# A change to a kernel

A Trainium2 kernel in raw Bass. Each change is traced through the code before it is run; then its result is given, and at the end why.

## The inputs

From the reference program:

~~~python
D_MODEL = 2048
BATCH = 1
SEQ = 256
DEPTH = 1
GLA_HEADS = 4
GLA_DK = (D_MODEL // 2) // GLA_HEADS
GLA_DV = D_MODEL // GLA_HEADS
GLA_GATE_RANK = 16
GLA_GATE_NORMALIZER = 16.0
GLA_CHUNK = 64
MLA_HEADS = 16
MLA_Q_RANK = D_MODEL // 4
MLA_KV_RANK = 512
MLA_NOPE = 128
MLA_ROPE = 64
MLA_V = 128
ROPE_THETA = 10000.0
Q_BLOCK = 128
FFN_HIDDEN = ((8 * D_MODEL // 3 + 255) // 256) * 256
NORM_EPS = 1e-6
N_MOD = 6
IN_WIDTHS = (GLA_HEADS * GLA_DK, GLA_HEADS * GLA_DK, GLA_HEADS * GLA_DV, GLA_HEADS * GLA_DV,
             GLA_GATE_RANK, MLA_Q_RANK, MLA_KV_RANK, MLA_ROPE, D_MODEL, D_MODEL)
IN_TOTAL = sum(IN_WIDTHS)
DEPTH_2 = 2
MEM_LEN = 256
HEAD_DIM = 128
MIX_W = D_MODEL
MEM_HEADS = 4
MEM_W = MEM_HEADS * HEAD_DIM
POOL_W = MIX_W - MEM_W
POOL_WINDOWS = (2, 4, 8, 16)
POOL_GROUPS = len(POOL_WINDOWS)
POOL_GC = POOL_W // POOL_GROUPS
NSA_W = MIX_W - MEM_W
NSA_HEADS = NSA_W // HEAD_DIM
NSA_KV_HEADS = 4
NSA_GROUP = NSA_HEADS // NSA_KV_HEADS
CMP_LEN = 32
def setup_inputs(seed=0):
    out = dict(first_inputs(seed))
    for name, value in second_inputs(seed + 1).items():
        if name != "x":
            out[name + "_2"] = value
    return out
def setup_inputs(seed=0):
    import zlib
    import numpy as np
    out = dict(_drawn_inputs(seed))
    spreads = {}
    factors = {'norm_mix_g': 8.0,
     'gla_onorm_g': 8.0,
     'mla_q_norm_g': 8.0,
     'mla_kv_norm_g': 8.0,
     'norm_ffn_g': 8.0,
     'mem_norm_g_2': 8.0,
     'a_pool_scale_2': 2.737,
     'kv_norm_g_2': 8.0,
     'cmp_pe_2': 4.339}
    for name, (base, spread) in spreads.items():
        noise = np.random.default_rng([zlib.crc32(name.encode()), seed]).standard_normal(out[name].shape)
        drawn = base * np.exp(spread * noise) if base else spread * noise
        out[name] = __import__('jax').numpy.asarray(drawn.astype(out[name].dtype))
    for name, factor in factors.items():
        out[name] = (out[name] * factor).astype(out[name].dtype)
    return out
~~~

## The kernel

This version passes the check below. Parts that the changes do not touch are left out, as marked.

~~~python
import math
from contextlib import ExitStack
import numpy as np
import concourse.bass as bass
from concourse import mybir
F32 = mybir.dt.float32
F32R = mybir.dt.float32r
I32 = mybir.dt.int32
ALU = mybir.AluOpType
ACT = mybir.ActivationFunctionType
AX = mybir.AxisListType
P = 128
S = 256
TT = S // P
D = 2048
DC = D // P
NT = 512
BLK = NT // P
EPS = 1e-6
GLA_H, GLA_DK, GLA_DV, RANK = 4, 256, 512, 16
LEVELS = 7
MLA_H, NOPE, ROPE, QR, KVR = 16, 128, 64, 512, 512
HALF_H = MLA_H // 2
FFN = 5632
FFN_PARTS = (6, 5)
MEM_H, HD = 4, 128
POOL_W, POOL_G, POOL_GC = 1536, 4, 384
NSA_H, NSA_G = 12, 4
CMP_LEN, CMP_STRIDE, CMP_HID = 32, 16, 256
NCMP = (S - CMP_LEN) // CMP_STRIDE + 1
# ... lines 31 to 52 left out
VECTORS = {}
# ... lines 54 to 65 left out
        at, w = CONST[name]
# ... lines 67 to 94 left out
class Product:
    def __init__(self, name, tiles, kp, kc=4, width=NT, split=True, mode="T", dmas=1, rider=0, late=False, across=False, flat=False):
        self.name, self.tiles, self.kp, self.kc, self.width = name, tiles, kp, kc, width
        self.split, self.mode, self.dmas, self.rider = split, mode, dmas, rider
        self.slots = kp + (kp // rider if rider else 0)
        for b in (2, 4):
            if (b * kp) % 4 == 0 and tiles % b == 0:
                break
        self.body, self.turns = (b, tiles // b) if tiles % b == 0 and (b * kp) % 4 == 0 else (tiles, 1)
        if late or flat:
            self.body, self.turns = tiles, 1
        self.order = [(tb, q) for tb in range(self.body) for q in range(kp)]
        if late:
            first = [(tb, q) for tb in range(2) for q in range(kp - 1)] + [(0, kp - 1), (1, kp - 1)]
            self.order = first + self.order[2 * kp:]
        if across:
            self.order = [(tb, q) for q in range(kp) for tb in range(tiles)]
# ... lines 112 to 117 stand in the diff
    return 1024 // STRIPS[s][1]
AHEAD_OF_ALL = [(0, 0)]
AFTER = {"mem_k0": [[(0, 1)], [(0, 2)], [(0, 3)], [(0, 4)]],
         "mem_v0": [[(0, 5)], [(0, 6)], [(0, 7)], [(1, 0), (1, 1)]],
# ... lines 122 to 136 left out
PRODUCTS += [Product("mla_wo", 4, 4, mode="N", rider=2, flat=True), Product("w_out", 4, 4, mode="N", flat=True)]
for _h, _n in enumerate(FFN_PARTS):
    PRODUCTS += [Product(f"ffn_in{_h}", 2 * _n, 4, mode="N", flat=True, rider=0 if _h else 4), Product(f"ffn_down{_h}", 4, _n, mode="N")]
PRODUCTS += [Product("pool_u", 3, 4), Product("pool_zu", 3, 4), Product("pool_qm", 1, 4), Product("pool_zm", 1, 4),
# ... lines 141 to 149 stand in the diff
             Product("nsa_zq", 3, 4), Product("nsa_qm", 1, 4), Product("nsa_zm", 1, 4),
             Product("nsa_out", 4, 4, mode="N", late=True)]
LAST_BY_HALVES = {"w_out": 1, "nsa_out": 2}
# ... lines 153 to 156 left out
G = {}
# ... lines 158 to 160 left out
USED = []
# ... lines 162 to 164 left out
def into_ring(kind, dmas, freed=1):
# ... lines 166 to 174 left out
_p = _s = _t = _d = 0
_a = STRIP_TILES
for _at in AHEAD_OF_ALL:
    strip_into_ring(*_at)
# ... lines 179 to 185 stand in the diff
        into_ring("ada" if _ada else "split" if _g.split else "plain", 1 if _ada else _g.dmas)
        for _at in AFTER[_g.name][_k] if _g.name in AFTER else ():
            strip_into_ring(*_at)
# ... lines 189 to 201 stand in the diff
    _g.precut = len(CUT_IN_NORM[_g.name][1]) if _g.name in CUT_IN_NORM else CUT_EARLY.get(_g.name, int(_g.first_ahead))
    G[_g.name] = _g
ADA_TILES = _a
class Norm:
    def __init__(self, name, n, split=True, sums="pairs", turns=False, tmp=False):
        self.name, self.n, self.split, self.sums, self.turns, self.tmp = name, n, split, sums, turns, tmp
# ... lines 208 to 212 left out
N = {}
_a = _c = _k = _m = _pl = _tm = _tu = _di = 0
for _g in NORMS:
    _g.k, _g.a0, _g.m0, _g.c0, _g.plain0, _g.tmp0, _g.turn0, _g.diag0 = _k, _a, _m, _c, _pl, _tm, _tu, _di
# ... lines 217 to 224 left out
    N[_g.name] = _g
# ... lines 226 to 234 left out
for _g in PRODUCTS:
    if _g.name in STEPS:
# ... lines 237 to 239 left out
class Steps:
    def __init__(self, eng, sem):
        self.eng, self.sem, self.n = eng, sem, 0
    def wait(self, ins):
        self.n += 1
        ins.then_inc(self.sem, 1)
        self.eng.wait_ge(self.sem, self.n)
def program(nc, A, out):
    with ExitStack() as ctx:
        def sem(name):
            return ctx.enter_context(nc.semaphore(name))
        base = (nc.sbuf_base + 63) // 64 * 64
        arena = ctx.enter_context(nc.sbuf_tensor("arena", [P, (nc.sbuf_usable_end - base - 64) // 4], F32))
        KB = 1024
        RAW, WHI, WLO, XB, HB, OB, BIG, SMALL = (k * KB for k in (0, 32, 48, 64, 80, 112, 144, 192))
# ... lines 255 to 262 stand in the diff
        o_hi = at("o_hi", OB, [P, DC, S], F32R)
        o_lo = at("o_lo", OB + 16 * KB, [P, DC, S], F32R)
        mem_rows = at("mem_rows", OB + 16 * KB, [P, TT, D])
# ... lines 266 to 330 left out
        kc = at("kc", BIG, [P, NSA_G, S])
        vc = at("vc", BIG + 4 * KB, [P, NSA_G, S])
        ks = at("ks", BIG + 8 * KB, [P, NSA_G, S])
        vs = at("vs", BIG + 12 * KB, [P, TT, NT])
        kw = at("kw", BIG + 16 * KB, [P, NSA_G, S])
# ... lines 336 to 346 stand in the diff
        small = [SMALL]
        def keep(name, shape, dt=F32):
            off = small[0]
# ... lines 350 to 377 left out
        tile_ps = [ctx.enter_context(nc.psum_tensor(f"tile_ps{i}", [P, 1024], F32)) for i in range(2)]
        misc_ps = [ctx.enter_context(nc.psum_tensor(f"misc_ps{i}", [P, 1024], F32)) for i in range(2)]
        bank = [misc_ps[i // 2][:, (i % 2) * 512:(i % 2 + 1) * 512] for i in range(4)]
# ... lines 381 to 384 left out
        def vec(name, i=0, n=1):
            a, _ = VECTORS[name]
            return cols[:, a + i:a + i + n]
        ident, ones = cst("ident"), cst("ones")
# ... lines 389 to 391 left out
        SCRATCH, SOURCE, DEST, GAIN = {}, {}, {}, {}
# ... lines 393 to 414 left out
        landed = [sem(f"landed{i}") for i in range(4)]
        cut_hi = sem("cut_hi")
        cut_lo = sem("cut_lo")
        piece_done = sem("piece_done")
# ... lines 419 to 453 left out
        gl_red, gl_o, gl_out = sem("gl_red"), sem("gl_o"), sem("gl_out")
        la_hi, la_lo, gla_rounded = sem("la_hi"), sem("la_lo"), sem("gla_rounded")
        ld_x_again = sem("ld_x_again")
# ... lines 457 to 463 stand in the diff
            return w.rearrange("(c p) n -> p c n", p=P)
        w_in = rows(A["w_in"][0])
        ada_w, w_out = rows(A["ada_w"][0]), rows(A["w_out"][0])
# ... lines 467 to 476 left out
        def ffn_cols(part):
            first = sum(FFN_PARTS[:part]) * NT
# ... lines 479 to 488 left out
        SRC = {"mem_k0": plain(mem_kv[0], 0), "mem_v0": plain(mem_kv[0], NT),
# ... lines 490 to 506 left out
        for n_, name in enumerate(("nsa_kc", "nsa_vc", "nsa_ks", "nsa_vs", "nsa_kw", "nsa_vw")):
# ... lines 508 to 516 left out
        def turns(eng, g, peel=False):
# ... lines 518 to 523 left out
        def do_next(steps):
            for do in steps:
                if do:
                    do()
                return
# ... lines 529 to 533 left out
        def in_groups(steps, sizes):
            at_ = [sum(sizes[:k]) for k in range(len(sizes))]
# ... lines 536 to 558 left out
        def placed(at_):
            return [at_.get(k) for k in range(max(at_) + 1)]
# ... lines 561 to 573 left out
        def tile_is_done(eng, g, i, tb):
            eng.wait_ge(piece_done, g.p0 + g.done_at[tb] + per(i, g.body * g.kp))
# ... lines 576 to 591 left out
        def strip_sums(s, n):
            base_ = bank[(3, 2, 3)[s]]
            part, b = n // (STRIPS[s][1] // P), n % (STRIPS[s][1] // P)
            at_ = part * DC + STRIPS[s][0] // P + b
            return base_[:, at_:at_ + 1]
        def psum_tile(g, tb):
            return tile_ps[(g.t0 + tb) % 2], taken[(g.t0 + tb) % 2]
        def pair_unit(h, tt, nk, scores, v, apart=1, **rest):
# ... lines 600 to 621 left out
        def nsa_units():
# ... lines 623 to 625 left out
            for h in range(0, NSA_H, 2):
                for tt in range(TT):
# ... lines 628 to 630 left out
                    at_ = slice(tt * NCMP, (tt + 1) * NCMP)
# ... lines 632 to 635 left out
                    for b, (k, v) in enumerate(((ks, vs), (kw, vw))):
                        units.append(pair_unit(
                            h, tt, nk, lambda h: [(nsa_q[:, h, q], k[:, group(h), 0:nk])],
                            lambda h: [v[:, j, gv(h)] for j in range(tt + 1)],
                            add=cst("causal")[:, 2 * P - nk:2 * P], gate=gate(1 + b), first=False, last=b == 1, **rest))
# ... lines 641 to 652 left out
        def _(sp):
            x_in, mem_in = A["x"][0], A["mem_2"][0]
            sp.dma_start(c_row[:], A["c"].rearrange("a (r p) -> (a r) p", p=P)).then_inc(ld_c, 16)
            sp.dma_start(const[:], A["const"]).then_inc(ld_const, 16)
            for tt in range(TT):
                sp.dma_start(mem_rows[:, tt], mem_in[tt * P:(tt + 1) * P]).then_inc(ld_mem[tt], 16)
            def free_slot(g, i, r):
# ... lines 660 to 667 stand in the diff
                    elif now:
                        sp.wait_ge(s_, BEFORE[kind][r - 3])
            def load_ada(g, i, tb, q):
                a, e, r = ada_place(g, tb, q)
                col = bass.ds(per(i, g.ada_tiles(g.body) * NT) + a * NT, NT)
                sp.dma_start(w_raw[r % 4][:].rearrange("p (c n) -> p c n", c=4),
                             ada_w[:, 4 * e:4 * e + 4, col]).then_inc(landed[r % 4], 16)
            def load_strip(s, n):
                r, (c0, w), nc_ = STRIP_RING[s, n], STRIPS[s], strip_chunks(s)
                if r >= 4:
                    free_slot(G["mem_k0"], 0, r)
                dst = w_raw[r % 4][:].rearrange("p (c a n) -> p c a n", c=nc_, a=2)
# ... lines 680 to 685 stand in the diff
                    for e, (tb, q) in enumerate(g.order):
                        free_slot(g, i, ring(g, tb, q))
                        slot = ring(g, tb, q) % 4
                        src = SRC[name](i, tb, g, q)
                        dst = w_raw[slot][:, 0:g.kc * g.width].rearrange("p (c n) -> p c n", c=g.kc)
                        parts = [(dst, src)]
                        if len(src.shape) == 4:
                            dst = dst.rearrange("p c (h e) -> p c h e", h=src.shape[2])
                            parts = [(dst[:, c], src[:, c]) for c in range(g.kc)]
                        elif name == "mla_kr":
                            parts = [(dst[:, :, k * ROPE:(k + 1) * ROPE], src) for k in range(2)]
                        assert len(parts) == g.dmas
                        for d_, s_ in parts:
                            sp.dma_start(d_, s_).then_inc(landed[slot], 16)
# ... lines 700 to 702 left out
                        if name in AFTER:
                            for s, n in AFTER[name][e]:
                                load_strip(s, n)
                            if name == "mem_k0" and e == 3:
                                sp.dma_start(x[:], x_in.rearrange("(t p) d -> p t d", p=P)).then_inc(ld_x, 16)
# ... lines 708 to 713 left out
            sp.wait_ge(piece_done, G["mem_v1"].p1)
            sp.dma_start(gk_w[0:RANK, :], A["gla_gk_w"][0]).then_inc(ld_gk, 16)
            sp.dma_start(gk_w[RANK:RANK + 1, :], A["gla_gk_b"]).then_inc(ld_gk, 16)
            load("gla_k")
            sp.dma_start(gla_const[:].rearrange("p a b c -> p (a b c)"), A["gla_const"]).then_inc(ld_gla, 16)
# ... lines 719 to 721 left out
            for hf in range(2):
                for name in ("mla_qn", "mla_qr", "mla_k", "mla_v"):
                    load(f"{name}{hf}")
            for name in ("mla_wo", "w_out", "ffn_in0", "ffn_down0", "ffn_in1", "ffn_down1",
# ... lines 726 to 733 stand in the diff
                tt, half = k // 2, k % 2
                sp.wait_ge(out_ready[half], tt + 1)
                cs = slice(half * (D // 2), (half + 1) * (D // 2))
                sp.dma_start(out[0, tt * P:(tt + 1) * P, cs], out_rows[:, tt, cs]).then_inc(st_out, 16)
            sp.wait_ge(st_out, 64)
            sp.wait_ge(st_mkv, 64)
        @block.gpsimd
        def _(pool):
            def mem_kv_load(i, after):
                pool.wait_ge(piece_done, G[after].p1)
# ... lines 744 to 754 left out
            def gate_to_row(i, part, mods):
# ... lines 756 to 759 left out
                if i == 0:
                    pool.wait_ge(piece_done, G["mla_wo"].p1)
# ... lines 762 to 767 left out
            pool.wait_ge(piece_done, G["gla_g"].p1)
# ... lines 769 to 771 left out
            pool.wait_ge(sw_turned, sum(FFN_PARTS))
            final_to_part(0)
            final_to_part(1)
            for tb in (2, 3):
                pool.wait_ge(row_gained, tb - 1)
                final_to_part(tb)
# ... lines 778 to 783 stand in the diff
        @block.tensor
        def _(pe):
            def mm(o, l, r, start, stop):
                return nc.tensor.matmul(o, l, r, start=start, stop=stop, skip_group_check=True)
            def product(name, x_hi, x_lo=None, ready=(), chunk_ready=None, between=(), peel=False):
                g, between = G[name], iter(between)
                for s_, v_ in ready:
                    pe.wait_ge(s_, v_)
                for i in turns(pe, g, peel):
                    for e_, (tb, q) in enumerate(g.order):
                        ps, tk = psum_tile(g, tb)
                        use = (g.t0 + tb) // 2
                        if use and q == 0:
                            pe.wait_ge(tk, use + per(i, g.body // 2))
                        if g.split:
                            s_ = g.s0 + e_
                            pe.wait_ge(cut_lo, s_ + 1 + per(i, g.body * g.kp))
                            slots = [w_hi[s_ % 2], w_lo[s_ % 2]]
                            passes = [(0, x_hi), (1, x_hi), (0, x_lo)]
                        else:
                            r = ring(g, tb, q)
                            pe.wait_ge(landed[r % 4], LANDED[r] + per(i, 16 * g.body * g.slots // 4))
                            slots, passes = [w_raw[r % 4]], [(0, x_hi)] + ([(0, x_lo)] if x_lo else [])
# ... lines 807 to 820 left out
                        for c in range(0 if by_halves else g.kc):
                            k = q * g.kc + c
                            begin, end = k == 0, k == g.kp * g.kc - 1
                            if tb == 0 and chunk_ready and (not peel or isinstance(i, int)):
                                for s_, v_ in chunk_ready(k):
                                    pe.wait_ge(s_, v_)
                            for a, (wi, xx) in enumerate(passes):
                                first, final = begin and a == 0, end and a == len(passes) - 1
                                xk = xx(tb, k)
                                if g.mode == "T":
                                    n = xk.shape[-1]
                                    pad = 1 if n == 1 else S
                                    for b in range((g.width + P - 1) // P):
                                        m = min(P, g.width - b * P)
                                        last = mm(ps[0:m, b * pad:b * pad + n], w[wi][:, c, b * P:b * P + m], xk,
                                                  first and (b * pad) % 512 == 0, final)
                                elif g.mode == "N":
# ... lines 838 to 845 stand in the diff
                                                  xk[:, gg * NCMP:(gg + 1) * NCMP], w[wi][:, c, :],
                                                  first and gg == 0, final)
                        last.then_inc(piece_done, 1)
# ... lines 849 to 854 stand in the diff
                pe.wait_ge(ada_done, 4 * (d + 1) + per(i, 4 * n))
                if d:
                    pe.wait_ge(ada_read, d + per(i, n))
# ... lines 858 to 867 left out
            def of(t, c0=0):
                return lambda tb, k: t[:, c0 + k, :]
# ... lines 870 to 916 left out
            def attention_steps(name, values=None):
                us, u0, f0 = UNITS[name], U0[name], FIN0[name]
                n, fins = len(us), [f0]
                def unit_step(s_):
                    if s_ + 1 < n:
                        e_ = s_ + 1
# ... lines 923 to 1103 left out
            for hf in range(2):
# ... lines 1105 to 1107 left out
                turn = rotations(f"mla_q{hf}", cst("rot_mla"), [mla_qr[:, c, :] for c in range(BLK)], f"mla_qr{hf}")
# ... lines 1109 to 1180 left out
                return [(taken[t % 2], t // 2 + 1)] if k % 3 == 0 else []
            product("pool_out", *o, chunk_ready=pooled_or_mem,
                    between=placed({**{k: do for k, do in enumerate([lambda: (mem_a_ready(), mem_a[0]())] + mem_a[1:])},
# ... lines 1184 to 1202 stand in the diff
            product("cmp_k2", of(hidden), ready=[(hid_ready, 1)])
            product("cmp_v2", of(hidden, 2))
            all_taken(pe, G["nsa_gl"])
# ... lines 1206 to 1213 left out
            in_zq, in_qm, in_zm, rest = nsa_woven(attention_steps("nsa"))
# ... lines 1215 to 1229 left out
        def _(act):
            own = Steps(act, act_step)
# ... lines 1232 to 1249 left out
            def cut(g, i, s_, p, r):
                act.wait_ge(landed[r % 4], LANDED[r] + per(i, 16 * g.body * g.slots // 4))
                if s_ >= 2:
                    act.wait_ge(piece_done, SPLIT_AT[s_ + i * g.body * g.kp - 2] + 1)
                for hf in halves(s_):
                    f(w_hi[s_ % 2][:, hf], w_raw[r % 4][:, hf], ACT.Copy).then_inc(cut_hi, 1)
# ... lines 1256 to 1262 left out
            held = []
            def let_go(cuts=None):
                while held and (cuts is None or held[0][0] <= cuts):
                    held.pop(0)[1]()
            def product(name, take=None, between=(), hold=False, later=()):
                g, between = G[name], iter(between)
                if g.split and not g.precut:
                    cut_first(g, 0)
                for i in range(g.turns):
                    for tb in range(g.body):
                        if g.split:
                            first = g.done_at[tb - 1] + 1 if tb else 1
                            for e in range(first, g.done_at[tb] + 1):
                                done = i == 0 and e < g.precut
                                if not done and not (e == g.body * g.kp and i == g.turns - 1 and not g.ahead):
                                    cut(g, i, g.s0 + e, g.p0 + e, ring_of(g, e))
                                let_go(e - first)
                                do_next(between)
                        let_go()
                        if take:
# ... lines 1283 to 1288 stand in the diff
                ps, tk = psum_tile(g, tb)
                tile_is_done(act, g, i, tb)
                take(i, tb, g, ps, tk)
            def copy_to(dst, func=ACT.Copy, scale=1.0, pre=()):
                def take(i, tb, g, ps, tk):
                    for s_, v_ in pre:
                        if tb == 0:
                            act.wait_ge(s_, v_)
                    d = dst(i, tb, g)
                    n = int(np.prod(d.shape[1:]))
                    src = ps[0:d.shape[0], 0:n]
                    if len(d.shape) == 3:
                        src = src.rearrange("p (a b) -> p a b", a=d.shape[1])
                    elif len(d.shape) == 4:
                        src = src.rearrange("p (a b c) -> p a b c", a=d.shape[1], b=d.shape[2])
                    f(d, src, func, scale=scale).then_inc(tk, 1)
                return take
            def chunks(t):
                return lambda i, tb, g: t[:, bass.ds(per(i, g.body * BLK) + tb * BLK, BLK), :]
# ... lines 1308 to 1332 left out
            def apply(name):
                n = N[name]
                cut_in_norm(name, -1)
                if n.split:
                    hi = DEST[name][0]
# ... lines 1338 to 1533 left out
            def latent_rows(name):
                n, dst = N[name], latent[name]
                def take(i, tb, g, ps, tk):
                    for tt in range(TT):
                        act.wait_ge(nm_sq, n.a0 + tt)
                        f(sq_out[:], ps[:, tt * NT:(tt + 1) * NT], ACT.Square, accum_out=row_var[:, tt:tt + 1]).then_inc(nm_sq, 1)
                    act.wait_ge(nm_var, n.k + 1)
                    f(row_rs[:, 0:TT], row_var[:, 0:TT], ACT.Sqrt).then_inc(nm_std, 1)
                    act.wait_ge(lat_root, 1 + (name == "ckv"))
                    act.wait_ge(piece_done, G["gla_wo"].p1)
                    for tt in range(TT):
                        last = f(dst[:, tt, :], ps[:, tt * NT:(tt + 1) * NT], ACT.Copy, scale=row_rs[:, tt:tt + 1])
                    last.then_inc(tk, 1)
                return take
            def latent_high(name):
                act.wait_ge(lat_turned, 1 + (name == "ckv"))
                hi = DEST[name][0]
# ... lines 1551 to 1566 left out
            def merged_high(tb):
                act.wait_ge(wo_turned, tb + 1)
                f(h_hi[:, BLK * tb:BLK * tb + BLK, :], misc_ps[0][:].rearrange("p (a b) -> p a b", a=BLK),
                  ACT.Copy).then_inc(wo_high, 1)
# ... lines 1571 to 1574 left out
            def silu_gate(part):
                def take(i, tb, g, ps, tk):
                    if tb % 2:
                        return
                    n = pairs_before(part) + tb // 2
                    if n:
                        act.wait_ge(sw_turned, n)
                    f(o_tmp[:, 0, :], ps[:], ACT.Silu).then_inc(tk, 1)
                return take
# ... lines 1584 to 1590 stand in the diff
            def spread_out(k):
                act.wait_ge(rs_spread, k + 1)
                f(rstd[:], bank[2][:, 0:S], ACT.Copy).then_inc(rs_ready, 1)
            def silu_tile(z):
                def later(tb, g):
# ... lines 1596 to 1598 left out
                    f(d, d, ACT.Silu).then_inc(z_gate, 1)
                return later
            def scaled_rows(dst):
                def take(i, tb, g, ps, tk):
                    for tt in range(TT):
                        last = f(dst[:, tt, :], ps[:, tt * NT:(tt + 1) * NT], ACT.Copy, scale=row_rs[:, tt:tt + 1])
                    last.then_inc(tk, 1)
                return take
# ... lines 1607 to 1632 left out
            def z_high(n_):
                act.wait_ge(zp_sum, n_ + 1)
                f(z_hi[n_][:], z_pe[:], ACT.Copy).then_inc(zp_hi, 1)
            product("nsa_ks", between=[None, None, None, lambda: z_high(0)])
            product("nsa_vs", scaled_rows(vs), between=[None, None, None, lambda: z_high(1)])
            def scale_x(tb):
                if tb >= 2:
                    act.wait_ge(row_turned, 2 * BLK + tb - 1)
                for tt in range(TT):
                    last = f(x_scaled[tb % 2][:, tt, :], x[:, tt, tb * NT:(tb + 1) * NT], ACT.Copy, scale=row_rs[:, tt:tt + 1])
                last.then_inc(xs_ready, 1)
            def nsa_high(tb):
# ... lines 1645 to 1660 stand in the diff
            product("cmp_k2", copy_to(lambda i, tb, g: k_cmp[:, :]))
            product("cmp_v2", copy_to(lambda i, tb, g: v_cmp[:, :]))
            in_zq, in_qm, in_zm, rest = nsa_woven(attention_steps("nsa"))
            product("nsa_zq", copy_to(chunks(silu_z), ACT.Silu), between=[None] * 4 + in_zq)
# ... lines 1665 to 1669 left out
        def _(dve):
            v = nc.vector
            own = Steps(dve, dve_step)
            def f32(t):
                return t.bitcast(F32)
            def cut(g, i, s_, p, r):
                for e, hf in enumerate(halves(s_)):
                    dve.wait_ge(cut_hi, 2 * s_ + e + 1 + per(i, 2 * g.body * g.kp))
                    ins = v.tensor_tensor(w_lo[s_ % 2][:, hf], w_raw[r % 4][:, hf], f32(w_hi[s_ % 2][:, hf]), ALU.subtract)
                ins.then_inc(cut_lo, 1)
# ... lines 1680 to 1688 left out
            held = []
            def let_go():
                while held:
                    held.pop(0)()
            def product(name, take=None, between=(), hold=False):
# ... lines 1694 to 1696 left out
                for i in range(g.turns):
                    for tb in range(g.body):
                        if g.split:
                            first = g.done_at[tb - 1] + 1 if tb else 1
                            for e in range(first, g.done_at[tb] + 1):
# ... lines 1702 to 1709 left out
                                if e == first:
                                    let_go()
                                do_next(between)
# ... lines 1713 to 1718 stand in the diff
            def read_ada(d):
                if d < ada_reads[0]:
                    return
# ... lines 1722 to 1724 left out
                v.tensor_reduce(mod[:, BLK * a:BLK * a + BLK], in_chunks(bank[3]), AX.X, ALU.add).then_inc(ada_read, 1)
            def ada_piece(g, i, tb, q):
# ... lines 1727 to 1730 left out
                dve.wait_ge(landed[r % 4], LANDED[r] + per(i, 16 * g.body * g.slots // 4))
# ... lines 1732 to 1735 left out
                for c in range(4):
# ... lines 1737 to 1739 left out
                    else:
# ... lines 1741 to 1744 left out
                        ins = v.scalar_tensor_tensor(acc, w[:, c, :], c_act[:, k:k + 1], acc, ALU.mult, ALU.add)
# ... lines 1746 to 1749 left out
            def strip_piece(s, n):
# ... lines 1751 to 1756 left out
                for c in range(nc_):
# ... lines 1758 to 1760 left out
                    else:
                        dve.wait_ge(strip_step, ops + c)
                        ins = v.scalar_tensor_tensor(acc, w[:, c, :], c_act[:, k:k + 1], acc, ALU.mult, ALU.add)
# ... lines 1764 to 1837 left out
            def apply(name, between=(), before={}):
# ... lines 1839 to 1851 left out
                for c in range(n.n + 1):
                    if c in before:
                        before[c]()
                    if c < n.n:
# ... lines 1856 to 1859 left out
                        if shift is None and n.turns:
                            ins = v.scalar_tensor_tensor(tmp[:, c % 2, :], turned_chunk(name, c), gain[:, c:c + 1], rstd[:],
# ... lines 1862 to 1894 left out
            def turn_key_heads(name, t, j):
                if j == 0:
                    all_taken(dve, G[name])
                turn_heads(t[0:32, 2 * j:2 * j + 2, :])
# ... lines 1899 to 1925 left out
                            z_tile = G["nsa_zq"].t0 + (u["chunk"] + u["apart"]) // BLK
# ... lines 1927 to 2233 left out
            def residual_low(name, tb):
                n = N[name]
                for c in range(BLK):
                    k = BLK * tb + c
                    if c % 2 == 0:
                        dve.wait_ge(nm_hi, n.c0 + k + 2)
                    src = misc_ps[tb % 2 if name == "nsa" else 0]
                    v.scalar_tensor_tensor(h_lo[:, k, :], src[:, c * S:(c + 1) * S], GAIN[name][:, k:k + 1],
                                           f32(h_hi[:, k, :]), ALU.mult, ALU.subtract).then_inc(nm_lo, 1)
            def by_root(dst, norms):
                def take(i, tb, g, ps, tk):
                    tile_is_done(dve, g, i, tb)
                    dve.wait_ge(rs_ready, norms)
                    v.tensor_tensor(dst(tb), in_chunks(ps[:]), rstd[:].unsqueeze(1).broadcast_to([P, BLK, S]),
                                    ALU.mult).then_inc(tk, 1)
                return take
            def four(t):
                return lambda tb: t[:, BLK * tb:BLK * tb + BLK, :]
            def pair_low(part, j):
                dve.wait_ge(sw_high, pairs_before(part) + j + 1)
                at_ = slice(BLK * j, BLK * j + BLK)
# ... lines 2255 to 2277 left out
            def centre(g_):
# ... lines 2279 to 2283 left out
                ins = v.scalar_tensor_tensor(run_b[:, cs, :], s_[:, cs, :], 0.5 ** (g_ + 1), u_t[:, cs, :],
# ... lines 2285 to 2296 left out
            def pool_take(i, tb, g, ps, tk):
# ... lines 2298 to 2302 left out
                for c in range(3):
                    cc = 3 * tb + c
                    ins = v.scalar_tensor_tensor(t[:, c, :], ps[:, c * S:(c + 1) * S], vec("a_pool_scale_2", cc),
# ... lines 2306 to 2315 left out
            def z_sum(n_, a):
                if a == 0:
                    if n_:
                        dve.wait_ge(zp_ready, n_)
                    all_taken(dve, G[("nsa_kc", "nsa_vc")[n_]])
                z = (kc, vc)[n_][:].rearrange("p g (n b) -> p b g n", b=CMP_STRIDE)[:, :, :, a:a + NCMP]
                for gg in range(NSA_G):
                    pe_ = vec("cmp_pe_2", n_ * CMP_LEN + 16 * a, 16).unsqueeze(2).broadcast_to([P, 16, NCMP])
                    ins = v.tensor_tensor(z_pe[:, 16 * a:16 * a + 16, gg * NCMP:(gg + 1) * NCMP], z[:, :, gg, :],
                                          pe_, ALU.add)
                if a:
                    ins.then_inc(zp_sum, 1)
            def z_low(n_):
                dve.wait_ge(zp_hi, n_ + 1)
                v.tensor_tensor(z_lo[n_][:], z_pe[:], f32(z_hi[n_][:]), ALU.subtract).then_inc(zp_ready, 1)
            product("nsa_kc", by_root(four(kc), 2), hold=True,
                    between=placed({0: lambda: residual_low("kv", 3), 2: lambda: row_roots(N["kv"])}))
# ... lines 2333 to 2343 stand in the diff
            product("nsa_gl")
            cut_first(G["nsa_zq"], 0)
            product("cmp_k2")
            product("cmp_v2")
            def gates_out():
                dve.wait_ge(gates_turned, 1)
                v.tensor_copy(gates[:], bank[3][:, 0:TT * 3 * NSA_H].rearrange("p (a b) -> p a b", a=TT)).then_inc(gates_ready, 1)
            in_zq, in_qm, in_zm, rest = nsa_woven(attention_steps("nsa"))
# ... lines 2352 to 2376 left out
~~~

## The check

Each version is built for the chip and then run in the instruction-level simulator with its race detector on. The run must end, and the outputs must be finite and agree with the reference within bounds. A version can fail by a data race, a semaphore race, a deadlock, NaN or inf, wrong values, a read of memory that it has not written, or a refusal by the build. The simulator fills memory that was never written with NaN and refuses most reads of bytes that still belong to an earlier tile.

## Change 1, to the kernel above

~~~diff
--- before.py
+++ after.py
@@ -112,6 +112,21 @@
         self.done_at = [self.order.index((tb, kp - 1)) + 1 for tb in range(self.body)]
     def ada_tiles(self, n):
         return n // self.rider if self.rider else 0
+class Pair:
+    def __init__(self, name, parts, turn):
+        self.name, self.parts, self.turn = name, parts, turn
+        self.split, self.rider, self.turns, self.dmas = True, 0, 1, 1
+        self.tiles = self.body = len(parts)
+        self.kp = self.slots = sum(p.kp for p in parts) // len(parts)
+        n, self.pieces = [0] * len(parts), []
+        for k in turn:
+            self.pieces.append((parts[k], n[k]))
+            n[k] += 1
+            if n[k] == parts[k].kp:
+                parts[k].done_at = [len(self.pieces)]
+        assert n == [p.kp for p in parts]
+    def ada_tiles(self, n):
+        return 0
 STRIPS = ((0, 512), (512, 1024), (1536, 512))
 STRIP_TILES = 8
 def strip_chunks(s):
@@ -141,9 +156,10 @@
              Product("pool_w", 4, 1, kc=3, width=POOL_GC), Product("pool_out", 4, 4, mode="N", late=True),
              Product("nsa_kc", 1, 4), Product("nsa_vc", 1, 4),
              Product("nsa_ks", 1, 4), Product("nsa_vs", 1, 4, mode="N"),
-             Product("nsa_kw", 1, 4), Product("nsa_vw", 1, 4, mode="N"),
-             Product("cmp_k1", 1, 4, kc=8, width=CMP_HID, mode="R"),
-             Product("cmp_v1", 1, 4, kc=8, width=CMP_HID, mode="R"),
+             Pair("kw_and_k1", (Product("nsa_kw", 1, 4), Product("cmp_k1", 1, 4, kc=8, width=CMP_HID, mode="R")),
+                  (0, 1, 0, 1, 0, 1, 1, 0)),
+             Pair("vw_and_v1", (Product("nsa_vw", 1, 4, mode="N"), Product("cmp_v1", 1, 4, kc=8, width=CMP_HID, mode="R")),
+                  (0, 1, 0, 1, 0, 1, 1, 0)),
              Product("nsa_q", 3, 4), Product("nsa_gl", 1, 1, kc=16, width=P),
              Product("cmp_k2", 1, 1, kc=2, width=HD, split=False),
              Product("cmp_v2", 1, 1, kc=2, width=HD, split=False, mode="C"),
@@ -179,7 +195,8 @@
 for _i, _g in enumerate(PRODUCTS):
     _g.r0, _g.p0, _g.s0, _g.t0, _g.a0, _g.d0 = len(LANDED), _p, _s, _t, _a, _d
     _g.at = []
-    for _k in range(_g.tiles * _g.slots):
+    _pair = isinstance(_g, Pair)
+    for _k in range(len(_g.pieces) if _pair else _g.tiles * _g.slots):
         _ada = _g.rider > 0 and _k % (_g.rider + 1) == _g.rider
         if not _ada:
             _g.at.append(len(LANDED))
@@ -189,13 +206,16 @@
     _g.at.append(len(LANDED))
     if _g.split:
         SPLIT_AT += range(_p, _p + _g.tiles * _g.kp)
-        USED += [_g.kc * _g.width] * (_g.tiles * _g.kp)
+        USED += [_q.kc * _q.width for _q, _ in _g.pieces] if _pair else [_g.kc * _g.width] * (_g.tiles * _g.kp)
     _p += _g.tiles * _g.kp
     _s += _g.tiles * _g.kp * _g.split
     _t += _g.tiles
     _a += _g.ada_tiles(_g.tiles)
     _d += _g.ada_tiles(_g.tiles)
     _g.p1, _g.t1 = _p, _t
+    for _k, _q in enumerate(_g.parts if _pair else ()):
+        _q.p0, _q.p1, _q.t0, _q.t1 = _g.p0, _p, _g.t0 + _k, _g.t0 + _k + 1
+        G[_q.name] = _q
     _next = PRODUCTS[_i + 1] if _i + 1 < len(PRODUCTS) else None
     _g.ahead = bool(_g.split and _next and _next.split and (_g.turns == 1 or _next.dmas == 1))
     _g.first_ahead = _i > 0 and PRODUCTS[_i - 1].ahead
@@ -255,8 +275,8 @@
         def at(name, off, shape, dt=F32):
             return nc.alloc_sbuf_tensor_at(name, shape, dt, offset=base + off)
         w_raw = [at(f"w_raw{i}", RAW + 8 * KB * i, [P, 2048]) for i in range(4)]
-        w_hi = [at(f"w_hi{i}", WHI + 8 * KB * i, [P, 2048], F32R) for i in range(2)]
-        w_lo = [at(f"w_lo{i}", WLO + 8 * KB * i, [P, 2048], F32R) for i in range(2)]
+        w_cut = at("w_cut", WHI, [P, 2, 2, 2048], F32R)
+        w_hi, w_lo = ([w_cut[:, part, i, :] for i in range(2)] for part in range(2))
         x = at("x", XB, [P, TT, D])
         h_hi = at("h_hi", HB, [P, DC, S], F32R)
         h_lo = at("h_lo", HB + 16 * KB, [P, DC, S], F32R)
@@ -336,11 +356,10 @@
         vw = at("vw", BIG + 20 * KB, [P, TT, NT])
         nsa_q = at("nsa_q", BIG + 24 * KB, [P, NSA_H, S])
         z_pe = at("z_pe", OB, [P, CMP_LEN, NSA_G * NCMP])
-        z_hi = [at(f"z_hi{i}", BIG + (24, 40)[i] * KB, [P, CMP_LEN, NSA_G * NCMP], F32R) for i in range(2)]
-        z_lo = [at("z_lo0", BIG + 32 * KB, [P, CMP_LEN, NSA_G * NCMP], F32R),
-                at("z_lo1", OB + 16 * KB, [P, CMP_LEN, NSA_G * NCMP], F32R)]
+        z_both = [at("z_both0", BIG + 24 * KB, [P, CMP_LEN, P], F32R), at("z_both1", OB + 16 * KB, [P, CMP_LEN, P], F32R)]
+        z_hi, z_lo = ([t[:, :, 64 * k:64 * k + NSA_G * NCMP] for t in z_both] for k in range(2))
         hidden = at("hidden", OB + 8 * KB, [P, 4, NSA_G * NCMP])
-        hid_rows = at("hid_rows", OB + 24 * KB, [NSA_G * NCMP, 2, CMP_HID])
+        hid_rows = at("hid_rows", BIG + 40 * KB, [P, 2, CMP_HID])
         gate_rows = at("gate_rows", OB + 26 * KB, [3 * NSA_H, S])
         v_cmp = at("v_cmp", OB + 30 * KB, [NCMP, NSA_G * HD])
         out_rows = at("out_rows", BIG + 16 * KB, [P, TT, D])
@@ -457,7 +476,7 @@
         at_s, at_masked, at_max, at_exp = sem("at_s"), sem("at_masked"), sem("at_max"), sem("at_exp")
         at_p, at_t, at_pt, at_o, at_fin = (sem(f"at_{n}") for n in ("p", "t", "pt", "o", "fin"))
         pl_t, pl_hi, pl_lo = sem("pl_t"), sem("pl_hi"), sem("pl_lo")
-        zp_sum, zp_hi, zp_ready = sem("zp_sum"), sem("zp_hi"), sem("zp_ready")
+        zp_sum, zp_hi, zp_ready, zp_pad = sem("zp_sum"), sem("zp_hi"), sem("zp_ready"), sem("zp_pad")
         hid_turned, hid_ready = sem("hid_turned"), sem("hid_ready")
         gates_turned, gates_ready = sem("gates_turned"), sem("gates_ready")
         def rows(w):
@@ -660,8 +679,8 @@
                 for kind, s_, n in (("split", cut_lo, g.body * g.kp * g.split),
                                     ("plain", piece_done, g.body * g.kp), ("ada", ada_done, 4 * g.ada_tiles(g.body)),
                                     ("strip", strip_step, 0)):
-                    r1 = r + g.body * g.slots
                     now = r >= 4 and KIND[r - 4] == kind
+                    r1 = r + (g.body * g.slots if g.turns > 1 else 0)
                     later = g.turns > 1 and KIND[r1 - 4] == kind
                     if later:
                         sp.wait_ge(s_, max(BEFORE[kind][r - 3] * now, BEFORE[kind][r1 - 3] - n) + per(i, n))
@@ -680,6 +699,13 @@
                 src = ada_w[:, :, 0:2 * D].rearrange("p c (a n) -> p c a n", a=2)[:, :, :, c0:c0 + w]
                 for c in range(nc_):
                     sp.dma_start(dst[:, c], src[:, n * nc_ + c]).then_inc(landed[r % 4], 16)
+            def load_pair(name):
+                g = G[name]
+                for e, (part, q) in enumerate(g.pieces):
+                    r = g.at[e]
+                    free_slot(g, 0, r)
+                    sp.dma_start(w_raw[r % 4][:, 0:part.kc * part.width].rearrange("p (c n) -> p c n", c=part.kc),
+                                 SRC[part.name](0, 0, part, q)).then_inc(landed[r % 4], 16)
             def load(name):
                 g = G[name]
                 for i in turns(sp, g):
@@ -726,8 +752,11 @@
                          "pool_u", "pool_zu", "pool_qm", "pool_zm"):
                 load(name)
             load("pool_w")
-            for name in ("pool_out", "nsa_kc", "nsa_vc", "nsa_ks", "nsa_vs", "nsa_kw", "nsa_vw",
-                         "cmp_k1", "cmp_v1", "nsa_q", "nsa_gl", "cmp_k2", "cmp_v2", "nsa_zq", "nsa_qm", "nsa_zm"):
+            for name in ("pool_out", "nsa_kc", "nsa_vc", "nsa_ks", "nsa_vs"):
+                load(name)
+            load_pair("kw_and_k1")
+            load_pair("vw_and_v1")
+            for name in ("nsa_q", "nsa_gl", "cmp_k2", "cmp_v2", "nsa_zq", "nsa_qm", "nsa_zm"):
                 load(name)
             load("nsa_out")
             for k in range(4):
@@ -778,6 +807,9 @@
             mem_kv_load(0, "pool_zm")
             pool.wait_ge(at_o, U0["mem_a"] + len(UNITS["mem_a"]))
             positions(1, "positions_2")
+            pool.wait_ge(piece_done, G["pool_out"].p1)
+            for n_ in range(2):
+                pool.memset(z_both[n_][:, :, NSA_G * NCMP:64].bitcast(F32), 0.0).then_inc(zp_pad, 1)
             mem_kv_load(1, "nsa_zm")
             pool.wait_ge(piece_done, G["nsa_zm"].p1)
             pool.dma_start(final_row[:], A["final_g_2"].unsqueeze(0).broadcast_to([P, D])).then_inc(ld_final, 16)
@@ -838,8 +870,6 @@
                                     for tt in range(TT):
                                         last = mm(ps[:, tt * 512:tt * 512 + g.width],
                                                   xk[:, tt * P:(tt + 1) * P], w[wi][:, c, 0:g.width], first, final)
-                                elif g.mode == "R":
-                                    last = mm(ps[0:NSA_G * NCMP, 0:g.width], xk, w[wi][:, c, :], first, final)
                                 else:
                                     for gg in range(NSA_G):
                                         last = mm(ps[0:NCMP, gg * HD:(gg + 1) * HD],
@@ -849,6 +879,35 @@
                         do_next(between)
                         if g.rider and q == g.kp - 1 and (tb + 1) % g.rider == 0:
                             ada_total(g, i, tb)
+            def side_by_side(name, operands, ready=(), between=()):
+                g, between = G[name], iter(between)
+                for e_, (part, q) in enumerate(g.pieces):
+                    ps, tk = psum_tile(part, 0)
+                    if q == 0:
+                        pe.wait_ge(tk, part.t0 // 2)
+                        for s_, v_ in ready if part.mode == "R" else ():
+                            pe.wait_ge(s_, v_)
+                    s_ = g.s0 + e_
+                    pe.wait_ge(cut_lo, s_ + 1)
+                    hi, lo = (t[s_ % 2][:, 0:part.kc * part.width].rearrange("p (c n) -> p c n", c=part.kc) for t in (w_hi, w_lo))
+                    for c in range(part.kc):
+                        k = q * part.kc + c
+                        begin, end = k == 0, k == part.kp * part.kc - 1
+                        if part.mode == "R":
+                            last = mm(ps[0:64 + NSA_G * NCMP, 0:2 * CMP_HID], operands[1][:, k, 0:64 + NSA_G * NCMP],
+                                      w_cut[:, :, s_ % 2, c * CMP_HID:(c + 1) * CMP_HID], begin, end)
+                            continue
+                        x_hi, x_lo = (t[:, k, :] for t in operands[0])
+                        for a, (w, x_) in enumerate(((hi, x_hi), (lo, x_hi), (hi, x_lo))):
+                            first, final = begin and a == 0, end and a == 2
+                            if part.mode == "T":
+                                for b in range(BLK):
+                                    last = mm(ps[:, b * S:(b + 1) * S], w[:, c, b * P:(b + 1) * P], x_, first and b % 2 == 0, final)
+                            else:
+                                for tt in range(TT):
+                                    last = mm(ps[:, tt * NT:(tt + 1) * NT], x_[:, tt * P:(tt + 1) * P], w[:, c, :], first, final)
+                    last.then_inc(piece_done, 1)
+                    do_next(between)
             def ada_total(g, i, tb):
                 a, n = g.a0 + tb // g.rider, g.ada_tiles(g.body)
                 d = a - g.a0 + g.d0
@@ -1184,19 +1243,22 @@
                                     **{k: lambda tb=tb: turn_residual("kv", tb) for tb, k in enumerate((9, 11, 14))}}))
             product("nsa_kc", *h, chunk_ready=as_normed("kv"),
                     between=placed({0: lambda: turn_residual("kv", 3), 3: lambda: spread_roots("kv")}))
-            for name in ("vc", "ks", "vs", "kw"):
+            for name in ("vc", "ks", "vs"):
                 product(f"nsa_{name}", *h)
+            side_by_side("kw_and_k1", ((h_hi, h_lo), z_both[0]), ready=[(zp_ready, 1), (zp_pad, 2)])
             turn_x_scaled = [lambda tb=tb: turn_residual("nsa", tb) for tb in range(BLK)]
-            product("nsa_vw", *h, between=turn_x_scaled)
-            for n_, kv in enumerate("kv"):
-                product(f"cmp_{kv}1", of(z_hi[n_]), of(z_lo[n_]), ready=[(zp_ready, n_ + 1)])
+            side_by_side("vw_and_v1", ((h_hi, h_lo), z_both[1]), ready=[(zp_ready, 2)],
+                 between=[turn_x_scaled[0], None, turn_x_scaled[1], None, turn_x_scaled[2], None, None, turn_x_scaled[3]])
             def turn_hidden():
                 all_taken(pe, G["cmp_v1"])
                 n60 = NSA_G * NCMP
                 for n_ in range(2):
                     for j in range(2):
-                        last = nc.tensor.transpose(bank[0][:, (2 * n_ + j) * n60:(2 * n_ + j + 1) * n60],
-                                                   hid_rows[:, n_, j * P:(j + 1) * P], ident[0:n60, 0:n60])
+                        at_ = 2 * n_ + j
+                        for part in (0, 64):
+                            rows_ = slice(part, part + n60)
+                            last = mm(bank[0][:, at_ * n60:(at_ + 1) * n60], hid_rows[rows_, n_, j * P:(j + 1) * P],
+                                      ident[rows_, rows_], at_ == 0 and part == 0, part == 64)
                 last.then_inc(hid_turned, 1)
             product("nsa_q", *h, chunk_ready=as_normed("nsa"), between=placed({3: turn_hidden}))
             product("nsa_gl", *h)
@@ -1283,6 +1345,18 @@
                             held.append((0, lambda i=i, tb=tb: take_tile(g, take, i, tb)))
                         for k, do in enumerate(later):
                             held.append((k + 1, lambda i=i, tb=tb, do=do: do(i * g.body + tb, g)))
+                if not hold:
+                    let_go()
+            def side_by_side(name, takes, between=(), hold=False):
+                g, between = G[name], iter(between)
+                assert g.precut == 1
+                for e in range(1, len(g.pieces) + 1):
+                    cut(g, 0, g.s0 + e, g.p0 + e, g.at[e])
+                    let_go()
+                    do_next(between)
+                    for part, take in zip(g.parts, takes):
+                        if part.done_at[0] == e and take:
+                            held.append((0, lambda part=part, take=take: take_tile(part, take, 0, 0)))
                 if not hold:
                     let_go()
             def take_tile(g, take, i, tb):
@@ -1584,7 +1658,7 @@
             def residual_high(name, tb):
                 act.wait_ge(row_turned, BLK * ("pool", "kv", "nsa").index(name) + tb + 1)
                 if name == "nsa":
-                    act.wait_ge(piece_done, G["nsa_vw"].p0 + tb + 1)
+                    act.wait_ge(piece_done, G["vw_and_v1"].p0 + (1, 3, 5, 8)[tb])
                 for c in range(BLK):
                     k = BLK * tb + c
                     f(h_hi[:, k, :], misc_ps[tb % 2 if name == "nsa" else 0][:, c * S:(c + 1) * S], ACT.Copy, scale=GAIN[name][:, k:k + 1]).then_inc(nm_hi, 1)
@@ -1645,16 +1719,14 @@
                 residual_high("nsa", tb)
                 if tb < 2:
                     scale_x(tb + 2)
-            product("nsa_kw", between=placed({2: lambda: scale_x(0), 3: lambda: scale_x(1)}))
-            product("nsa_vw", scaled_rows(vw), between=placed({tb + 1: lambda tb=tb: nsa_high(tb) for tb in range(3)}))
+            side_by_side("kw_and_k1", (None, None), between=placed({4: lambda: scale_x(0), 6: lambda: scale_x(1)}))
+            side_by_side("vw_and_v1", (scaled_rows(vw), None), hold=True,
+                 between=placed({2: lambda: nsa_high(0), 4: lambda: nsa_high(1), 6: lambda: nsa_high(2)}))
             n60 = NSA_G * NCMP
-            for n_, kv in enumerate("kv"):
-                product(f"cmp_{kv}1", copy_to(lambda i, tb, g: hid_rows[:, n_, :], ACT.Silu),
-                        between=() if n_ else [lambda: nsa_high(3)])
             def copy_hidden():
                 act.wait_ge(hid_turned, 1)
-                f(hidden[:], bank[0][:, 0:4 * n60].rearrange("p (a b) -> p a b", a=4), ACT.Copy).then_inc(hid_ready, 1)
-            product("nsa_q", copy_to(chunks(nsa_q)), between=placed({4: copy_hidden}))
+                f(hidden[:], bank[0][:, 0:4 * n60].rearrange("p (a b) -> p a b", a=4), ACT.Silu).then_inc(hid_ready, 1)
+            product("nsa_q", copy_to(chunks(nsa_q)), between=placed({0: lambda: nsa_high(3), 4: copy_hidden}))
             product("nsa_gl", copy_to(lambda i, tb, g: gate_rows[:, :], ACT.Sigmoid), hold=True)
             cut_first(G["nsa_zq"], 0)
             let_go()
@@ -1713,6 +1785,17 @@
                         let_go()
                         if take:
                             held.append(lambda i=i, tb=tb: take(i, tb, g, *psum_tile(g, tb)))
+                if not hold:
+                    let_go()
+            def side_by_side(name, takes, between=(), hold=False):
+                g, between = G[name], iter(between)
+                for e in range(1, len(g.pieces) + 1):
+                    cut(g, 0, g.s0 + e, g.p0 + e, g.at[e])
+                    let_go()
+                    do_next(between)
+                    for part, take in zip(g.parts, takes):
+                        if part.done_at[0] == e and take:
+                            held.append(lambda part=part, take=take: take(0, 0, part, *psum_tile(part, 0)))
                 if not hold:
                     let_go()
             ada_reads = [0]
@@ -2333,11 +2416,18 @@
             product("nsa_vc", by_root(four(vc), 2))
             product("nsa_ks", by_root(four(ks), 2), between=[None, lambda: z_sum(0, 0), lambda: z_sum(0, 1)])
             product("nsa_vs", between=[lambda: z_low(0), lambda: z_sum(1, 0), lambda: z_sum(1, 1)])
-            product("nsa_kw", by_root(four(kw), 2), between=[lambda: z_low(1)])
-            product("nsa_vw", between=placed({tb + 1: lambda tb=tb: residual_low("nsa", tb) for tb in range(3)}))
-            product("cmp_k1", between=[lambda: residual_low("nsa", 3)])
-            product("cmp_v1")
-            product("nsa_q", between=placed({**{2 * i_ + j: lambda name=name, t=t, j=j: turn_key_heads(name, t, j)
+            def hidden_sum(n_):
+                def take(i, tb, g, ps, tk):
+                    tile_is_done(dve, g, i, tb)
+                    rows_ = slice(0, 64 + NSA_G * NCMP)
+                    own.wait(v.tensor_copy(hid_rows[rows_, n_, :], ps[rows_, 0:CMP_HID]))
+                    v.tensor_tensor(hid_rows[rows_, n_, :], hid_rows[rows_, n_, :], ps[rows_, CMP_HID:2 * CMP_HID], ALU.add).then_inc(tk, 1)
+                return take
+            side_by_side("kw_and_k1", (by_root(four(kw), 2), hidden_sum(0)), between=[lambda: z_low(1)], hold=True)
+            side_by_side("vw_and_v1", (None, hidden_sum(1)), hold=True,
+                 between=placed({2 * tb + 2: lambda tb=tb: residual_low("nsa", tb) for tb in range(3)}))
+            product("nsa_q", between=placed({**{2 * i_ + j: lambda name=name, t=t, j=j: (residual_low("nsa", 3) if (name, j) == ("nsa_ks", 0) else None,
+                                                                                         turn_key_heads(name, t, j))
                                                 for i_, (name, t) in enumerate((("nsa_ks", ks), ("nsa_kw", kw))) for j in range(2)},
                                              **{4 * tb + 6 + j: lambda tb=tb, j=j: turn_query_heads(tb, j)
                                                 for tb in range(2) for j in range(2)}}))
~~~

### Trace

**1. The hunks.**
- `Pair` holds two products, `pieces`, and one `done_at` per part.
- The lists change to `kw_and_k1` and `vw_and_v1`, both with turn (0,1,0,1,0,1,1,0). Ring, `USED`, and part `p0/t0/t1` are extended.
- `w_cut` [P,2,2,2048] replaces four tiles. `z_both0` is at BIG+24K and `z_both1` at OB+16K. `hid_rows` moves to BIG+40K.
- Semaphore `zp_pad` is new, `r1` changes in `free_slot`, and `load_pair` is new.
- Pool memsets columns 60:64 of each `z_both`.
- PE drops mode R, gains `side_by_side`, and `turn_hidden` becomes accumulated matmuls.
- ACT gets `side_by_side`, `residual_high` thresholds (1,3,5,8), moved `scale_x`/`nsa_high`, and Silu in `copy_hidden`.
- DVE gets `side_by_side` and `hidden_sum`, and `residual_low` is moved.

**2. Counters.** Each Pair has tiles 2 and kp 4, so `_p` and `_s` grow by 8 and `_t` by 2, the same total as the two products it replaces. `USED` gets eight entries of 2048 (4·512 and 8·256). The piece loop runs `len(_g.pieces)`=8 times, then `_g.at.append` gives `at[8]`, the next product's first slot. Both Pairs are split with turns 1 and dmas 1, so `ahead` holds for nsa_vs and for both Pairs. `precut` is 1 unless the unprinted `CUT_IN_NORM` or `CUT_EARLY` names them, and the assert would expose that. The counts agree.

**3. Loads.** `load_pair` calls `free_slot(g, 0, r)`. With turns 1, `later` is false, so the wait is `BEFORE[kind][r - 3]` for the kind of r−4. The changed `r1` therefore has no effect here. Both weights came through the old `load` with dmas=1, hence as single 3-D sources, and the destination is `kc*width` wide. This is sound.

**4. Weight slots.** `w_cut[:, part, i, :]` lies at WHI + 16K·part + 8K·i. That gives hi at 32K and 40K and lo at 48K and 56K, the old addresses. ACT cuts e=1..8 and waits `SPLIT_AT[s-2]+1`. For e=8 that is piece 6 done, so slot parity is protected. DVE cuts after `cut_hi`.

**5. PSUM tiles.** Let kw be tile t. Then k1 is t+1, vw t+2 and v1 t+3. PE waits `tk >= t0//2` at each part's q==0. Is there a cycle at vw?
- PE needs kw taken. DVE appends that take at e=8 and keeps it because of `hold=True`.
- DVE releases it after cut 1 of the next pair, which needs ACT's cut of that piece, which needs piece 7 of kw_and_k1. That piece is already done.
- k1's take is appended at e=7 and released after cut 8. It waits for p0+7.
- At the start, k1 needs nsa_vs taken. ACT releases that at the end of its nsa_vs product.

No cycle exists.

**6. The k1 matmul.** The stationary operand is `z_both[:, k, 0:124]`: hi in 0:60, zeros in 60:64, lo in 64:124. The moving operand is [P,2,256] with part stride 4096, so N=512 into one bank. Every column has the same start flag. Columns 0:256 hold z·Whi and 256:512 hold z·Wlo, with hi rows above lo rows. The sum of all four is the old three terms plus lo·lo, which is harmless. The output is 2-D against a 3-D moving pattern, both with 512 elements. The Trainium skill does not say that the two patterns must have equal rank.

**7. z producers.** `z_high(n)`, then `z_low(n)` after `zp_hi`, then `zp_ready`. PE waits `(zp_ready, 1), (zp_pad, 2)` for k1 and `(zp_ready, 2)` for v1. `zp_pad` has two increments of 1, both from Pool, and the wait asks for 2. `z_low(1)` runs in DVE between[0] of kw_and_k1, and its `z_high(1)` is in ACT's nsa_vs. The memset is 0.0 through an F32 view, and zero needs no rounding.

**8. Could the memset land on live bytes?** `z_both1` is OB+16..32K, the range of `o_lo`, which pool_out may read. Pool waits `piece_done >= G["pool_out"].p1` and earlier `at_o` for all mem_a units. `z_both0` is BIG+24..40K. Pool-stage tiles and `x_scaled` are declared in omitted lines, so their placement cannot be checked. Printed later tenants include `nsa_q` (BIG+24..36K), `gate_rows` (OB+26K) and `v_cmp` (OB+30K). All are written from products that PE finishes after both pairs. `hid_rows` ends at BIG+42K, clear of `z_both0`.

**9. The residual turn.** vw pieces stand at e=0,2,4,7, so chunks 4tb..4tb+3 have been read when 1,3,5,8 pieces are done. This matches the tuple.
- PE turns tb=0,1,2,3 after pieces 0,2,4,7.
- ACT runs `nsa_high(0)` after cut 3, (1) after cut 5 and (2) after cut 7. Those cuts need pieces 1, 3 and 5 done, which PE reaches without later help.
- Turn 2 needs `scale_x(2)` (inside `nsa_high(0)`) and `residual_low(0)` (DVE index 2). Turn 3 needs `scale_x(3)` and low(1) at index 4.
- High(3) and low(3) sit at nsa_q index 0. PE needs their chunks only at q=3, behind cuts that do not depend on it.

The order is live.

**10. `scale_x` moved.** Index 4 follows cut 5, which waits for piece 3, hence DVE cut 3, which follows `z_low(1)`. That is at least as late as before relative to z_pe.

**11. `hidden_sum`.** The copy is PSUM to SBUF and `own.wait` closes the same-engine read-after-write. The add takes one SBUF and one PSUM operand, both starting at partition 0, which is legal. Rows 60:64 are zero products and therefore finite. `then_inc(tk)` comes on the second read.

**12. `turn_hidden`.** It runs at nsa_q index 3 after `all_taken(pe, G["cmp_v1"])`. v1's take follows `residual_low("nsa",2)` on DVE, so `misc_ps[0]` is free of residual 2. Residual 3 uses `misc_ps[1]`. vw's take on ACT is released after nsa_q's first cut. Each matmul is K=60, M=128, N=60, giving `hid_rows.T` times the identity block. Start is set only at `at_ == 0 and part == 0`. That clears the bank's bits. Each later region's part 0 overwrites and its part 64 adds. Silu is applied after the sum, which is the right place.

**13. Row tiles.** Parts 0 and 64 start at SBUF partitions 0 and 64, hence in disjoint row tiles, and both write bank 0. Trainium skill "PSUM — Partial Sum Buffer" states that TensorE writes from different row tiles of one tiling mode into one bank × quadrant collide on hardware. No semaphore separates the eight matmuls. Both writes are on one in-order engine queue, and whether the simulator's detector models this overlap inside TensorE is not shown. It stays a real risk.

**14. `turn_key_heads`.** `all_taken(dve, G["nsa_kw"])` at nsa_q index 2 uses the part's own `t1`=t0+1, and DVE took kw in the previous pair. This is live and consistent.

**15. Weighing.** Counters, slots, takes and residual order close. What remains is the row-tile pair in `turn_hidden` and the unprinted placement of `x_scaled` and the pool-stage tiles. The riskiest new access that does close is the pad memset under `o_lo`, closed by `pool.wait_ge(piece_done, G["pool_out"].p1)`. The forecast is a pass, with a race as the likeliest alternative.

Verdict before the run: it passes the check (chance of passing: 70 in 100).

### Result

The version failed with a data race.

~~~text
PsumBankConflict: PSUM bank conflict (core 0): PE WRITE(misc_ps0) and the earlier PE WRITE(misc_ps0) both use PSUM bank 4, partitions 0-31, and nothing orders them: the earlier instruction is PE instruction #12211 and engine PE is only synchronized with PE instructions through #12114. PSUM collision: two Tensor Engine matmuls from different row tiles (stationary operands at SBUF partitions 0 and 64, tiling mode 64x128) write the same PSUM bank quadrant (partitions 0-127 and 0-127) without ordering. The PE array runs different row tiles of one tiling mode concurrently; on trn2 this is NRT error 1004 (PSUM_COLLISION) at 4 or more fp32 columns per matmul and silently wrong sums at 1-2 columns.
Prior Instruction I-14560 :  PE Matmult wait:S[taken1]>=54 out=[dt.float32@misc_ps0_set:[[1024, 128], [1, 60]]] in=[dt.float32@const_148_set:[[766, 60], [1, 60]], dt.float32@hid_rows_144_set:[[512, 60], [1, 128]]] start_tensor_calc=True stop_tensor_calc=False tile_size=(64, 128) tile_position=(0, 0) 
Current Instruction I-14561 :  PE Matmult out=[dt.float32@misc_ps0_set:[[1024, 128], [1, 60]]] in=[dt.float32@const_148_set+49088:[[766, 60], [1, 60]], dt.float32@hid_rows_144_set+32768:[[512, 60], [1, 128]]] start_tensor_calc=False stop_tensor_calc=True tile_size=(64, 128) tile_position=(64, 0) 
~~~

## Trying a fix

Step 13 found this: I-14560 and I-14561 are the `part` 0 and 64 matmuls of `turn_hidden` into `misc_ps0`, PSUM bank 4, at tile positions (0, 0) and (64, 0). Both must use one row tile, which queue order covers; `ident` columns can select the half.

~~~diff
--- before.py
+++ after.py
@@ -1257,7 +1257,6 @@
                         at_ = 2 * n_ + j
                         for part in (0, 64):
-                            rows_ = slice(part, part + n60)
-                            last = mm(bank[0][:, at_ * n60:(at_ + 1) * n60], hid_rows[rows_, n_, j * P:(j + 1) * P],
-                                      ident[rows_, rows_], at_ == 0 and part == 0, part == 64)
+                            last = mm(bank[0][:, at_ * n60:(at_ + 1) * n60], hid_rows[0:64 + n60, n_, j * P:(j + 1) * P],
+                                      ident[0:64 + n60, part:part + n60], at_ == 0 and part == 0, part == 64)
                 last.then_inc(hid_turned, 1)
             product("nsa_q", *h, chunk_ready=as_normed("nsa"), between=placed({3: turn_hidden}))
~~~

All eight matmuls now contract partitions 0 to 123 from partition 0, so no two row tiles meet in the bank. `ident` columns 0:60 and 64:124 select the two halves, and their sum is unchanged. The new reads are rows 60:64 of `hid_rows`; `hidden_sum` writes them with finite zeros, so they add nothing. No count or space changes. The main remaining risk is a later fault that this message hid, such as an overlap with an unprinted tile. Chance of passing: 85 in 100.

The patched version passed the check.

The run confirms that one row tile for all eight matmuls cures the collision; it was not run on a chip. "Both must use one row tile" is too strong: a wait or an explicit drain at each change of row tile would also do, and so would separate banks with the two halves added afterwards. "The new reads are rows 60:64 of `hid_rows`" omits `ident` entries outside its two diagonal blocks. That those entries are zero rests on contents of `ident` that are left out here; the passing values agree with it.

## Why change 1 failed

The rule that step 13 took from the Trainium skill's PSUM page decides the case, and accumulating matmuls are not exempt from it. Before the change each `nc.tensor.transpose` read `hid_rows` from partition 0 and ended its own region, so only one row tile was in use.

A chip would be harmed: 60 fp32 columns are above the stated 4, so error 1004 is due (not run).

The trace in hindsight. Step 13 had the rule and the two row tiles, then weakened it with "Both writes are on one in-order engine queue" and with doubt about the detector. The queue is no protection here, because different row tiles run concurrently and the rule leaves their ordering to software. All eight matmuls are issued on every run, so this was a certain fault. Step 15 nevertheless ranked it with unprinted placements and forecast a pass.

Step 12 is wrong where it relies on part 0 overwriting before part 64 adds. Different row tiles do not have that order; in the patched version, with one row tile, they do.

Step 8's list of printed later tenants omits `out_rows`, at BIG+16..32K, which shares BIG+24..32K with `z_both0`. The omission played no part in this fault.

The deciding steps that hold are 6 and 11: the pad makes rows 60:64 finite zeros, and `hidden_sum` writes them, so the patched version may contract across them. Its pass showed no second fault.

To carry over. When two matmuls use different row tiles of one tiling mode, as K ≤ 64 operands at partitions 0 and 64 do here, check whether they write the same PSUM bank quadrant, be they halves of one contraction or not. If they do with nothing ordering them, it is a collision, accumulation included, even though one engine issues both.
